# A change to a kernel

A Trainium2 kernel in Tile. Each change is traced through the code before it is run; then its result is given, and at the end why.

## The inputs

From the reference program:

~~~python
D_MODEL = 1024
BATCH = 1
SEQ = 512
DEPTH = 2
DEC_BATCH = 1
DEC_SEQ = 256
PAST_LEN = 128
A_GROUPS = ((128, 1), (512, 4), (2048, 16))
A_HEADS = 8
A_HEAD_DIM = 64
A_WIDTH = A_HEADS * A_HEAD_DIM
A_QKV_W = len(A_GROUPS) * A_WIDTH
B_HEADS = 4
B_DK = 128
B_DV = 256
B_KW = B_HEADS * B_DK
B_VW = B_HEADS * B_DV
B_GATE_RANK = 16
B_GATE_TAU = 16.0
B_CHUNK = 64
D_FF = 4 * D_MODEL
EPS = 1e-6
NEG = -1e30
IN_SPLITS = [A_QKV_W, A_QKV_W, A_QKV_W,
             B_KW, B_KW, B_VW, B_VW,
             B_GATE_RANK, B_GATE_RANK,
             D_MODEL, D_MODEL]
IN_COLS = int(sum(IN_SPLITS))
IN_SPLIT_POINTS = [int(c) for c in np.cumsum(IN_SPLITS)[:-1]]
kernel_name = "hybrid_dilated_gla_encoder"
_drawn_inputs = setup_inputs
def setup_inputs(seed: int = 0) -> dict:
    key = jax.random.key(seed)
    ks = jax.random.split(key, 16)
    f32 = jnp.float32
    def nrm(k, shape, scale):
        return jax.random.normal(k, shape, f32) * scale
    return {
        "x_prompt": nrm(ks[0], (BATCH, SEQ, D_MODEL), 1.0),
        "x_sample": nrm(ks[1], (DEC_BATCH, DEC_SEQ, D_MODEL), 1.0),
        "norm_mix_g": 1.0 + nrm(ks[2], (DEPTH, D_MODEL), 0.02),
        "w_in": nrm(ks[3], (DEPTH, D_MODEL, IN_COLS), D_MODEL ** -0.5),
        "gla_w_gate_fwd": nrm(ks[4], (DEPTH, B_GATE_RANK, B_KW), B_GATE_RANK ** -0.5),
        "gla_b_gate_fwd": nrm(ks[5], (DEPTH, B_KW), 0.1),
        "gla_w_gate_bwd": nrm(ks[6], (DEPTH, B_GATE_RANK, B_KW), B_GATE_RANK ** -0.5),
        "gla_b_gate_bwd": nrm(ks[7], (DEPTH, B_KW), 0.1),
        "gla_norm_g": 1.0 + nrm(ks[8], (DEPTH, B_DV), 0.02),
        "w_branch_a": nrm(ks[9], (DEPTH, A_WIDTH, D_MODEL), A_WIDTH ** -0.5),
        "w_branch_b": nrm(ks[10], (DEPTH, B_VW, D_MODEL), B_VW ** -0.5),
        "w_out": nrm(ks[11], (DEPTH, D_MODEL, D_MODEL), D_MODEL ** -0.5),
        "norm_ffn_g": 1.0 + nrm(ks[12], (DEPTH, D_MODEL), 0.02),
        "w_ff1": nrm(ks[13], (DEPTH, D_MODEL, D_FF), D_MODEL ** -0.5),
        "w_ff2": nrm(ks[14], (DEPTH, D_FF, D_MODEL), D_FF ** -0.5),
        "final_norm_g": 1.0 + nrm(ks[15], (D_MODEL,), 0.02),
    }
def setup_inputs(seed=0):
    import zlib
    import numpy as np
    out = dict(_drawn_inputs(seed))
    spreads = {}
    factors = {'norm_mix_g': 2.862,
     'gla_b_gate_fwd': 3.953,
     'gla_b_gate_bwd': 4.224,
     'gla_norm_g': 6.832,
     'final_norm_g': 8.11,
     'norm_ffn_g': 8.0}
    for name, (base, spread) in spreads.items():
        noise = np.random.default_rng([zlib.crc32(name.encode()), seed]).standard_normal(out[name].shape)
        drawn = base * np.exp(spread * noise) if base else spread * noise
        out[name] = __import__('jax').numpy.asarray(drawn.astype(out[name].dtype))
    for name, factor in factors.items():
        out[name] = (out[name] * factor).astype(out[name].dtype)
    return out
~~~

## The kernel

This version passes the check below. Parts that the changes do not touch are left out, as marked.

~~~python
from collections import deque
from contextlib import ExitStack
import numpy as np
import concourse.bass as bass
import concourse.tile as tile
from concourse import mybir
from concourse._compat import with_exitstack
F32 = mybir.dt.float32
F32R = mybir.dt.float32r
U8 = mybir.dt.uint8
AF = mybir.ActivationFunctionType
ALU = mybir.AluOpType
DM = 1024
SEQ = 512
DEC = 256
T = SEQ + DEC
DEPTH = 2
EPS = 1e-6
BIG = 1e30
NT = T // 128
NK = DM // 128
C_VA = 3072
# ... lines 23 to 26 left out
C_GL = 7680
C_GA = 7712
C_GB = 8736
SPLITS = ((0, SEQ), (SEQ, DEC))
V_SLICES = tuple((i * 264, min(264, 1568 - i * 264)) for i in range(6))
SLOPES = np.exp2(np.float32(-8.0) * np.arange(1, 25, dtype=np.float32) / np.float32(24)).astype(np.float32)
def shape_constants():
# ... lines 34 to 39 left out
    same = (p[None, :] % 4) == (p[:, None] % 4)
    half = (p[None, :] // 64) == (p[:, None] // 64)
# ... lines 42 to 66 left out
def encoder(ctx: ExitStack, tc: tile.TileContext, a, y_prompt, y_sample):
    nc = tc.nc
    PS = bass.MemoryType.PSUM
    cst = ctx.enter_context(tc.tile_pool(name="cst", bufs=1))
    big = ctx.enter_context(tc.tile_pool(name="big", bufs=36))
    wraw = ctx.enter_context(tc.tile_pool(name="wraw", bufs=2))
    wsp = ctx.enter_context(tc.tile_pool(name="wsp", bufs=6))
# ... lines 74 to 77 left out
    drm = ctx.enter_context(tc.tile_pool(name="drm", bufs=1, space=bass.MemoryType.DRAM))
    scope = {}
    def b3(name, dt=F32, shape=(128, T)):
        return big.tile(list(shape), dt, tag="b3", name=name)
    def s1(name, dt=F32, shape=(128, 256)):
        return scope["s1"].tile(list(shape), dt, tag="s1", name=name)
    def k2(name, dt, tag="k2"):
        return scope[tag].tile([128, 2, 256], dt, tag=tag, name=name)
    def st(name, shape):
        return stp.tile(list(shape), F32, tag=name, name=name)
    def pm(name, shape=(128, 512)):
        return pmx.tile(list(shape), F32, tag="pm", name=name)
    def sub(out, x, hi):
        nc.vector.tensor_tensor(out, x, hi.bitcast(F32), op=ALU.subtract)
# ... lines 92 to 99 left out
    ident = cst.tile([128, 128], F32, name="ident")
    nc.vector.tensor_copy(ident, mats1[:, 256:384])
    ones = cst.tile([128, 128], F32, name="ones")
# ... lines 103 to 105 left out
    gmix = cst.tile([128, DEPTH, NK], F32, name="gmix")
    gffn = cst.tile([128, DEPTH, NK], F32, name="gffn")
# ... lines 108 to 110 left out
    qsc = cst.tile([128, 4, 2], F32, name="qsc")
# ... lines 112 to 114 left out
    glT = cst.tile([98, T], F32R, name="glT")
    wgate = cst.tile([98, 1024], F32R, name="wgate")
    v_dram = drm.tile([T, 1536], F32, name="v_dram")
    o_dram = drm.tile([T, 4, 132], F32, name="o_dram")
    x_dram = drm.tile([DM, T], F32, name="x_dram")
# ... lines 120 to 122 left out
    def wunit(parts, nk, nco):
        raw = wraw.tile([128, nk, nco], F32, tag="raw", name="raw")
        c = 0
        for src, n in parts:
            nc.sync.dma_start(out=raw[:, :, c:c + n], in_=src.rearrange("(k p) c -> p k c", p=128))
            c += n
        hi = wsp.tile([128, nk, nco], F32R, tag="w", name="whi")
        lo = wsp.tile([128, nk, nco], F32R, tag="w", name="wlo")
        nc.scalar.copy(hi, raw)
        sub(lo, raw, hi)
        return hi, lo
    def passes(hi, lo, xh, xl):
        return ((hi, xh), (hi, xl), (lo, xh))
    stream = deque()
    pending = deque()
    current = []
    def add(makers, body):
        entry = {"makers": list(makers), "units": [], "body": body}
        stream.append(entry)
        pending.extend((entry, m) for m in entry["makers"])
    def make_units(entry, ahead):
        while pending and (len(entry["units"]) < len(entry["makers"]) or ahead > 0):
            if len(entry["units"]) == len(entry["makers"]):
# ... lines 146 to 151 stand in the diff
                if not stream:
                    return None
                entry = stream.popleft()
                make_units(entry, 1)
                current.append(entry["body"](entry["units"]))
            try:
                return next(current[0])
            except StopIteration:
                current.clear()
    def run_dense():
        while dense_piece() is not None:
            pass
    def weave(steps, total):
        done = 0.0
        for i, step in enumerate(steps):
            step()
            while done < total * (i + 1) / len(steps):
                t = dense_piece()
                if t is None:
                    break
                done += t
# ... lines 173 to 178 left out
    def feat_tile(unit, ci, x, t0, n, i, evac):
        hi, lo = unit
        acc = pac.tile([128, 512], F32, tag="acc", name="acc")
# ... lines 182 to 187 left out
    def feat_dense(w, c0, x, evac, ncol=128, stagger=0, between=None):
        nkt = len(x)
        per = 8 // nkt
        head = ncol // 128 - stagger
        def maker(i, m):
            return lambda: wunit([(w[:nkt * 128, c0 + i * 128:c0 + (i + m) * 128], m * 128)], nkt, m * 128)
        def body(i):
            def f(units):
                for ci in range(per):
                    for t0, n in SPLITS:
                        yield from feat_tile(units[0], ci, x, t0, n, i + ci, evac)
            return f
        for i in range(0, head, per):
            add([maker(i, per)], body(i))
        if stagger:
            def f(units):
                for t0, n in SPLITS:
                    for i, u in enumerate(units):
# ... lines 206 to 214 stand in the diff
                    hi, lo = units[k // 4]
                    return [(y[:, bs], w[:, k % 4, :]) for w, y in passes(hi, lo, *x[k])]
                yield from mm_group(acc, nco, NK, operands, 3 * nco / 2400)
                evac(b, acc)
# ... lines 219 to 242 stand in the diff
        nc.vector.tensor_tensor(t, r, r, op=ALU.mult)
# ... lines 244 to 260 stand in the diff
        hi, lo = alloc_hi("sph", F32R), alloc_lo("spl2", F32R)
# ... lines 262 to 282 stand in the diff
        vsA = b3("vsA", shape=(128, 5, 128))
        vsB = b3("vsB", shape=(128, 3, 128))
        v1, v2 = b3("v1", shape=(128, NT, 128)), b3("v2", shape=(128, NT, 128))
        vd = v_dram
        for g, vv in ((1, v1), (2, v2)):
            cg = g * 512 + c
            nc.sync.dma_start(out=vv[:, 0:4, :], in_=vd[0:SEQ, cg:cg + 128].rearrange("(i r) c -> i r c", r=4))
            src = vd[SEQ:T, cg:cg + 128].rearrange("(i t r) c -> r i t c", t=2, r=2)
            for rr in range(2):
                nc.sync.dma_start(out=vv[rr * 64:(rr + 1) * 64, 4:6, :], in_=src[rr])
        for vv, t0, n in ((vsA, 0, SEQ), (vsB, SEQ, DEC)):
# ... lines 294 to 298 left out
        o0 = b3("o0", shape=(128, NT, 128))
        s0 = st("s0", (128, 2, NT, 2))
        def unit(kind, b):
            lo, hi = 0, 256
            if kind == 0:
                lo = 64 if b in (0, 4) else 0
                hi = 192 if b in (3, 5) else 256
            c0, kx = (lo, 128), (128 - lo, hi - 128)
            bs = slice(b * 128, (b + 1) * 128)
            oh = oht.tile([128, 132], F32, tag="oh", name="oh") if kind else None
            pr = []
            pT = []
            def scores():
                sp = pm("sp", (128, 2, 256))
                for hh in range(2):
                    pb = slice(hh * 64, hh * 64 + 64)
                    if kind == 0:
# ... lines 316 to 326 stand in the diff
                    t = s1("t")
                    nc.vector.tensor_tensor_reduce(out=t[:, lo:hi], in0=sp[:, hh, lo:hi], in1=bt[:, lo:hi], op0=ALU.add,
                                                   op1=ALU.min, scale=slope, scalar=3e38, accum_out=nm)
                    nc.scalar.activation(t[:, lo:hi], t[:, lo:hi], AF.Exp, bias=nm, scale=-1.0, accum_out=ls)
                    pr.append(t)
            def transposes():
                pt = pm("pt", (128, 2, 2, 128))
                for hh in range(2):
                    for g in range(2):
                        nc.tensor.transpose(pt[0:kx[g], g, hh, :], pr[hh][:, c0[g]:c0[g] + kx[g]], ident)
                for g in range(2):
                    t = s1("ptx", shape=(128, 2, 128))
                    pT.append(t)
                    (nc.vector.tensor_copy if g else nc.scalar.copy)(t[0:kx[g]], pt[0:kx[g], g])
            def values():
                op = pm("op", (128, 2, 64))
                for hh in range(2):
                    hc = slice(hh * 64, hh * 64 + 64)
                    vs, bl = (vsA, b) if b < 4 else (vsB, b - 4)
                    for g in range(2):
                        v = vs[0:kx[g], bl + g, hc] if kind == 0 else (v1, v2)[g][:, b, hc]
                        nc.tensor.matmul(op[:, hh, :], pT[g][0:kx[g], hh, :], v, start=(g == 0), stop=(g == 1))
                nc.vector.tensor_copy(oh[:, 0:128] if kind else o0[:, b, :], op.rearrange("p a b -> p (a b)"))
                if kind == 1:
# ... lines 351 to 357 left out
        def combine():
# ... lines 359 to 374 left out
            for i, t in ((0, o0), (1, on)):
# ... lines 376 to 378 left out
                nc.vector.tensor_tensor(tv, tv, ev.to_broadcast([128, 2 * NT, 64]), op=ALU.mult)
            nc.vector.tensor_tensor(o0, o0, on, op=ALU.add)
        def finish():
            mt = b3("mt")
            for t0, n in SPLITS:
                tp = pm("tp")
                for j in range(n // 128):
                    nc.tensor.transpose(tp[:, j * 128:(j + 1) * 128], o0[:, t0 // 128 + j, :], ident)
                nc.vector.tensor_copy(mt[:, t0:t0 + n], tp[:, :n])
            nc.sync.dma_start(out=ma_dram[p * 128:(p + 1) * 128, :], in_=mt)
        return skewed([unit(kind, b) for kind in (1, 0) for b in range(NT)], 1) + [combine, finish]
    def skewed(stages, lag):
        n = len(stages[0])
        out = []
        for i in range(len(stages) + lag * (n - 1)):
            for j in reversed(range(n)):
# ... lines 395 to 431 stand in the diff
        need_kd = ((0, 1, 2, 4), (1, 2, 3, 5))
        kdh, kdl, qi, att, state, os = {}, {}, {}, {}, {}, {}
        dec = st("dec", (128, 2, NT))
        ssum = st("ssum", (128, NT))
        ktok = b3("ktok", shape=(128, NT, 128))
        mt = [b3("mbt") for _ in range(2)]
        def vv(b):
            i, j = divmod(b, 3)
            return vh[i][:, j, :], vl[i][:, j, :]
        def k_tokens():
            for t0, n in SPLITS:
                tp = pm("tp")
                for j in range(n // 128):
                    nc.tensor.transpose(tp[:, j * 128:(j + 1) * 128], kt[:, t0 + j * 128:t0 + (j + 1) * 128], ident)
                nc.scalar.copy(ktok[:, t0 // 128:(t0 + n) // 128, :], tp[:, :n].rearrange("p (b c) -> p b c", c=128))
        def pair(b):
# ... lines 448 to 458 left out
            def decays(d):
# ... lines 460 to 474 left out
                last = 127 if d == 0 else 0
# ... lines 476 to 505 left out
        sums = {}
        def carry(d, b, nxt):
            def f():
                up = pm("up", (128, 256))
                for i, (x, y) in enumerate(passes(kdh[d, b], kdl[d, b], *vv(b))):
                    nc.tensor.matmul(up, x, y, start=(i == 0), stop=(i == 2))
                sn = s1("sn")
                prev = sums.pop((d, b), None)
                if prev is None:
                    nc.vector.tensor_copy(sn, up)
                else:
                    nc.vector.scalar_tensor_tensor(sn, prev, dec[:, d, b:b + 1], up, op0=ALU.mult, op1=ALU.add)
                sums[d, nxt] = sn
                sh, sl = s1("sh", F32R), s1("sl", F32R)
                nc.scalar.copy(sh, sn)
                sub(sl, sn, sh)
                state[d, nxt] = sh, sl
            return f
        def output(b):
            def f():
                op = pm("go", (128, 256))
                mm = list(passes(*att.pop(b), *vv(b)))
                for d in range(2):
                    if (d, b) in state:
                        mm += passes(*qi.pop((d, b)), *state.pop((d, b)))
                for i, (x, y) in enumerate(mm):
                    nc.tensor.matmul(op, x, y, start=(i == 0), stop=(i == len(mm) - 1))
                o = s1("o")
                nc.vector.tensor_copy(o, op)
                sq = s1("osq")
                nc.scalar.activation(sq, o, AF.Square, accum_out=ssum[:, b:b + 1])
                os[b] = o
            return f
        rs = []
        def scale():
# ... lines 541 to 544 left out
        def finish(b):
            def f():
                tp = pm("tp", (128, 2, 2, 128))
                for j in range(2):
                    i, jj = divmod(b + j, 3)
                    o = os[b + j]
                    nc.vector.scalar_tensor_tensor(o, o, rs[0][:, b + j:b + j + 1], gt[i][:, jj, :],
                                                   op0=ALU.mult, op1=ALU.mult)
                    for f in range(2):
                        nc.tensor.transpose(tp[:, f, j, :], o[:, f * 128:(f + 1) * 128], ident)
                for f in range(2):
                    dst = mt[f][:, b * 128:(b + 2) * 128]
                    src = tp[:, f].rearrange("p j c -> p (j c)")
                    nc.scalar.copy(dst, src) if f else nc.vector.tensor_copy(dst, src)
            return f
        def store():
            for f in range(2):
                nc.sync.dma_start(out=mb_dram[(2 * hd + f) * 128:(2 * hd + f + 1) * 128, :], in_=mt[f])
        (l4, a4, b4, t4), (l2, a2, b2, t2), (l0, a0, b0, t0) = (pair(b) for b in (4, 2, 0))
        return [l4, k_tokens, l2, a4, b4, l0, a2, t4, b2, carry(1, 5, 4), carry(0, 4, 5), a0, t2, b0, output(4),
# ... lines 565 to 598 stand in the diff
            cs = slice(i * 128, (i + 1) * 128)
            for r0 in (0, 32, 64):
                nc.sync.dma_start(out=raw[r0 + i * 16:r0 + (i + 1) * 16, :, cs], in_=a[w][l].rearrange("r (h c) -> r h c", h=4))
            for r0 in (96, 97):
                nc.sync.dma_start(out=raw[r0:r0 + 1, :, cs], in_=a[bs][l:l + 1].rearrange("o (h c) -> o h c", h=4))
# ... lines 604 to 669 stand in the diff
        ffp = ffn.enter_context(tc.tile_pool(name=f"ffp{l}", bufs=15))
        def f3(name, dt=F32, shape=(128, T)):
            return ffp.tile(list(shape), dt, tag="f3", name=name)
        sgb = []
        def gate_b(k):
# ... lines 675 to 681 stand in the diff
            gate_b(k)
        def evac(k, t0, n, acc):
            s = ta[k][:, t0:t0 + n]
            nc.vector.scalar_tensor_tensor(s, s, 1.0, acc[:, :n], op0=ALU.add, op1=ALU.mult)
        feat_dense(a["w_branch_a"][l], 0, xa, evac, ncol=DM)
        run_dense()
        xb = [split_from(mb_dram, k, f3 if k < 7 else b3, b3) for k in range(NK)]
        for k in range(4, NK):
            gate_b(k)
        mg = []
        def evac(k, t0, n, acc):
            s = sgb[k][:, t0:t0 + n]
            nc.vector.scalar_tensor_tensor(s, s, 1.0, acc[:, :n], op0=ALU.add, op1=ALU.mult)
            nc.vector.tensor_tensor(s, s, ta[k][:, t0:t0 + n], op=ALU.add)
            if len(mg) <= k:
                mg.append((b3("mgh", F32R), b3("mgl", F32R)))
            mh, ml = mg[k]
            nc.scalar.copy(mh[:, t0:t0 + n], s)
            sub(ml[:, t0:t0 + n], s, mh[:, t0:t0 + n])
        feat_dense(a["w_branch_b"][l], 0, xb, evac, ncol=DM)
        run_dense()
        xT = []
        for k in range(NK):
# ... lines 705 to 773 stand in the diff
def kernel(**inputs):
    import concourse.bacc as bacc
    from concourse.bass_utils import run_bass_kernel_spmd
    nc = bacc.Bacc("TRN2", target_bir_lowering=False, num_devices=1)
    arrays, args = {}, {}
    given = {n: np.ascontiguousarray(np.asarray(inputs[n])) for n in _INS}
    given.update(shape_constants())
    for name, v in given.items():
        arrays[f"in_{name}"] = v
        args[name] = nc.dram_tensor(f"in_{name}", v.shape, mybir.dt.from_np(v.dtype), kind="ExternalInput").ap()
    y_prompt = nc.dram_tensor("y_prompt", (1, SEQ, DM), F32, kind="ExternalOutput").ap()
    y_sample = nc.dram_tensor("y_sample", (1, DEC, DM), F32, kind="ExternalOutput").ap()
    with tile.TileContext(nc) as tc:
        encoder(tc, args, y_prompt, y_sample)
    r = run_bass_kernel_spmd(nc, [arrays], core_ids=[0])
    return r.results[0]["y_prompt"], r.results[0]["y_sample"]
~~~

## The check

Each version is built for the chip and then run in the instruction-level simulator with its race detector on. The run must end, and the outputs must be finite and agree with the reference within bounds. A version can fail by a data race, a semaphore race, a deadlock, NaN or inf, wrong values, a read of memory that it has not written, or a refusal by the build. The simulator fills memory that was never written with NaN and refuses most reads of bytes that still belong to an earlier tile. Tile gives a tile its slot at its first write; tiles of one tag take their slots in the order in which the code first writes them, while other ready work may be reordered; a deadlock over slots is found when the kernel is built.

## Change 1, to the kernel above

~~~diff
--- before.py
+++ after.py
@@ -146,6 +146,9 @@
                 ahead -= 1
             e, m = pending.popleft()
             e["units"].append(m())
+    def prefetch():
+        if stream:
+            make_units(stream[0], 0)
     def dense_piece():
         while True:
             if not current:
@@ -206,9 +209,9 @@
                         yield from feat_tile(u, 0, x, t0, n, head + i, evac)
                     between(t0, n)
             add([maker(head + i, 1) for i in range(stagger)], f)
-    def tok_dense(parts_of, nco, x, evac):
+    def tok_dense(parts_of, nco, x, evac, order=tuple(range(NT))):
         def f(units):
-            for b in range(NT):
+            for b in order:
                 acc = pac.tile([128, 512], F32, tag="acc", name="acc")
                 bs = slice(b * 128, (b + 1) * 128)
                 def operands(k):
@@ -219,24 +222,42 @@
                 yield 3 * nco / 2400
         add([lambda u=u: wunit(parts_of(u), 4, nco) for u in range(2)], f)
     class Norm:
-        def __init__(self, tmp=b3):
-            self.tmp = tmp
-            self.acc = {t0: b3("nacc", shape=(128, n)) for t0, n in SPLITS}
-        def add(self, k, xt, t0, n):
+        def __init__(self, g, lo=b3, tmp=b3, tokens=False):
+            self.g, self.lo, self.tmp, self.tokens = g, lo, tmp, tokens
+            self.h = [None] * NK
+            self.acc = {}
+            self.r = self.rt = self.rh = None
+        def add(self, k, x, t0, n):
+            if self.h[k] is None:
+                self.h[k] = b3("hh", F32R), (self.lo if k < 6 else b3)("hl", F32R)
+            hh, hl = (y[:, t0:t0 + n] for y in self.h[k])
+            g = self.g[:, k:k + 1]
+            nc.scalar.activation(hh, x, AF.Copy, scale=g)
+            nc.vector.scalar_tensor_tensor(hl, x, g, hh.bitcast(F32), op0=ALU.mult, op1=ALU.subtract)
             if k == 0:
-                nc.scalar.activation(self.acc[t0], xt[:, t0:t0 + n], AF.Square)
-                return
-            sq = self.tmp("sq", shape=(128, n))
-            nc.scalar.activation(sq, xt[:, t0:t0 + n], AF.Square)
-            nc.vector.tensor_tensor(self.acc[t0], self.acc[t0], sq, op=ALU.add)
-        def rstd(self, t0, n):
+                self.acc[t0] = b3("nacc", shape=(128, n))
+                nc.scalar.activation(self.acc[t0], x, AF.Square)
+            else:
+                sq = self.tmp("sq", shape=(128, n))
+                nc.scalar.activation(sq, x, AF.Square)
+                nc.vector.tensor_tensor(self.acc[t0], self.acc[t0], sq, op=ALU.add)
+        def finish(self, t0, n):
+            if self.r is None:
+                self.r = b3("nr")
+                if self.tokens:
+                    self.rt, self.rh = st("rt", (128, NT)), st("rh", (128, NT))
             ss = pm("ss")
             nc.tensor.matmul(ss[:, :n], ones, self.acc[t0], start=True, stop=True)
             v = self.tmp("nv", shape=(128, n))
             nc.vector.tensor_scalar(v, ss[:, :n], 1.0 / DM, EPS, op0=ALU.mult, op1=ALU.add)
-            r = self.tmp("nr", shape=(128, n))
-            inv_sqrt(v, r, self.tmp("nt", shape=(128, n)))
-            return r
+            inv_sqrt(v, self.r[:, t0:t0 + n], self.tmp("nt", shape=(128, n)))
+            if self.tokens:
+                tp = pm("tp", (128, 4, 128))
+                for j in range(n // 128):
+                    nc.tensor.transpose(tp[:, j, :], self.r[:, t0 + j * 128:t0 + (j + 1) * 128], ident)
+                bs = slice(t0 // 128, (t0 + n) // 128)
+                nc.vector.tensor_copy(self.rt[:, bs], tp[:, 0:n // 128, 0])
+                nc.vector.tensor_scalar(self.rh[:, bs], self.rt[:, bs], 0.5, None, op0=ALU.mult)
     def inv_sqrt(v, r, t):
         nc.scalar.activation(t, v, AF.Ln)
         nc.scalar.activation(r, t, AF.Exp, scale=-0.5)
@@ -244,17 +265,9 @@
         nc.vector.tensor_tensor(t, t, v, op=ALU.mult)
         nc.vector.tensor_scalar(t, t, -0.5, 1.5, op0=ALU.mult, op1=ALU.add)
         nc.vector.tensor_tensor(r, r, t, op=ALU.mult)
-    class Normed:
-        def __init__(self, lo=b3):
-            self.h = [(b3("hh", F32R), (lo if k < 6 else b3)("hl", F32R)) for k in range(NK)]
-        def part(self, xT, norm, g, t0, n):
-            r = norm.rstd(t0, n)
-            for k in range(NK):
-                t = norm.tmp("ht", shape=(128, n))
-                nc.vector.scalar_tensor_tensor(t, xT[k][:, t0:t0 + n], g[:, k:k + 1], r, op0=ALU.mult, op1=ALU.mult)
-                hh, hl = (x[:, t0:t0 + n] for x in self.h[k])
-                nc.scalar.copy(hh, t)
-                sub(hl, t, hh)
+    def gate(out, x, r):
+        nc.vector.tensor_tensor(out, x, r, op=ALU.mult)
+        nc.scalar.activation(out, out, AF.Tanh, scale=0.5)
     def split_from(dram, k, alloc_hi, alloc_lo):
         x = b3("spl")
         nc.sync.dma_start(out=x, in_=dram[k * 128:(k + 1) * 128, :])
@@ -262,21 +275,23 @@
         nc.scalar.copy(hi, x)
         sub(lo, x, hi)
         return hi, lo
-    def attention_dense(p, w_in, h):
+    def attention_dense(p, w_in, nm):
         q, k = [None] * 3, [None] * 3
         for g in (1, 2, 0):
             for which, lst in ((0, q), (1, k)):
                 def evac(ci, t0, n, acc, g=g, which=which, lst=lst):
                     if t0 == 0:
                         lst[g] = b3("qk")
-                    o, i = lst[g][:, t0:t0 + n], acc[:, :n]
+                    o, i, r = lst[g][:, t0:t0 + n], acc[:, :n], nm.r[:, t0:t0 + n]
                     if g:
-                        o, i = o.rearrange("p (r i) -> p r i", r=4), i.rearrange("p (i r) -> p r i", r=4)
+                        o = o.rearrange("p (r i) -> p r i", r=4)
+                        i, r = (y.rearrange("p (i r) -> p r i", r=4) for y in (i, r))
                     if which == 0:
-                        nc.vector.tensor_scalar(o, i, qsc[:, p, min(g, 1):min(g, 1) + 1], None, op0=ALU.mult)
+                        nc.vector.scalar_tensor_tensor(o, i, qsc[:, p, min(g, 1):min(g, 1) + 1], r,
+                                                       op0=ALU.mult, op1=ALU.mult)
                     else:
-                        nc.scalar.copy(o, i)
-                feat_dense(w_in, which * 1536 + g * 512 + p * 128, h, evac)
+                        nc.vector.tensor_tensor(o, i, r, op=ALU.mult)
+                feat_dense(w_in, which * 1536 + g * 512 + p * 128, nm.h, evac)
         return q, k
     def attention_steps(p, q, k):
         c = p * 128
@@ -316,11 +331,14 @@
                         k0 = b * 128 - 64
                         nc.tensor.matmul(sp[:, hh, lo:hi], q[0][pb, bs], k[0][pb, k0 + lo:k0 + hi],
                                          start=True, stop=True)
-                        nm, ls = s0[:, 0, b, hh:hh + 1], s0[:, 1, b, hh:hh + 1]
                     else:
                         for g in (1, 2):
                             nc.tensor.matmul(sp[:, hh, (g - 1) * 128:g * 128], q[g][pb, bs], k[g][pb, bs],
                                              start=True, stop=True)
+                for hh in range(2):
+                    if kind == 0:
+                        nm, ls = s0[:, 0, b, hh:hh + 1], s0[:, 1, b, hh:hh + 1]
+                    else:
                         nm, ls = oh[:, 128 + hh:129 + hh], oh[:, 130 + hh:131 + hh]
                     bt = dist[:, 0 if kind == 0 else (1 if b < 4 else 2), :]
                     slope = float(SLOPES[(0 if kind == 0 else 8) + 2 * p + hh])
@@ -395,37 +413,40 @@
                 if 0 <= i - lag * j < len(stages):
                     out.append(stages[i - lag * j][j])
         return out
-    def gla_dense(hd, w_in, h, gn):
+    def gla_dense(hd, w_in, nm, gn):
         qk = {}
         vh, vl, gt = [], [], []
         def evac_qk(ci, t0, n, acc, c0):
             if t0 == 0:
                 qk[c0] = b3("gqk")
             o = qk[c0][:, t0:t0 + n]
+            r = nm.r[:, t0:t0 + n]
             if c0 == C_QB:
-                nc.vector.tensor_scalar(o, acc[:, :n], 128.0 ** -0.5, None, op0=ALU.mult)
+                nc.vector.scalar_tensor_tensor(o, acc[:, :n], 128.0 ** -0.5, r, op0=ALU.mult, op1=ALU.mult)
             else:
-                nc.scalar.copy(o, acc[:, :n])
+                nc.vector.tensor_tensor(o, acc[:, :n], r, op=ALU.mult)
         def evac_v(b, acc):
             i, j = divmod(b, 3)
             if j == 0:
                 vh.append(b3("vh", F32R, (128, 3, 256)))
                 vl.append(b3("vl", F32R, (128, 3, 256)))
-            nc.scalar.copy(vh[i][:, j, :], acc[:, 0:256])
-            sub(vl[i][:, j, :], acc[:, 0:256], vh[i][:, j, :])
+            r = nm.rt[:, b:b + 1]
+            nc.scalar.activation(vh[i][:, j, :], acc[:, 0:256], AF.Copy, scale=r)
+            nc.vector.scalar_tensor_tensor(vl[i][:, j, :], acc[:, 0:256], r, vh[i][:, j, :].bitcast(F32),
+                                           op0=ALU.mult, op1=ALU.subtract)
         def evac_r(b, acc):
             i, j = divmod(b, 3)
             if j == 0:
                 gt.append(b3("gt", F32, (128, 3, 256)))
             th = s1("th")
-            nc.scalar.activation(th, acc[:, 0:256], AF.Tanh, scale=0.5)
+            nc.scalar.activation(th, acc[:, 0:256], AF.Tanh, scale=nm.rh[:, b:b + 1])
             nc.vector.scalar_tensor_tensor(th, th, 1.0, acc[:, 0:256], op0=ALU.add, op1=ALU.mult)
-            nc.vector.tensor_tensor(gt[i][:, j, :], th, gn, op=ALU.mult)
+            nc.vector.scalar_tensor_tensor(gt[i][:, j, :], th, nm.rt[:, b:b + 1], gn, op0=ALU.mult, op1=ALU.mult)
         for c0 in (C_QB, C_KB):
-            feat_dense(w_in, c0 + hd * 128, h, lambda ci, t0, n, acc, c0=c0: evac_qk(ci, t0, n, acc, c0))
+            feat_dense(w_in, c0 + hd * 128, nm.h, lambda ci, t0, n, acc, c0=c0: evac_qk(ci, t0, n, acc, c0))
         for c0, evac in ((C_VB, evac_v), (C_RB, evac_r)):
             tok_dense(lambda u, c0=c0: [(w_in[u * 512:(u + 1) * 512, c0 + hd * 256:c0 + (hd + 1) * 256], 256)],
-                      256, h, evac)
+                      256, nm.h, evac)
         return qk, vh, vl, gt
     def gla_steps(hd, qk, vh, vl, gt):
         qt, kt = qk[C_QB], qk[C_KB]
@@ -565,34 +586,108 @@
                 output(5), carry(1, 3, 2), t0, carry(0, 0, 1), carry(1, 2, 1), carry(0, 1, 2),
                 carry(1, 1, 0), carry(0, 2, 3), output(1), output(0), output(2), output(3),
                 scale, finish(0), finish(2), finish(4), store]
+    class Last:
+        def __init__(self, xT):
+            self.xT = xT
+            self.x = [b3("xt") for _ in range(NK)]
+            self.fs = st("fs", (128, NT, 4))
+        def at(self, b, u):
+            i, j = divmod(4 * b + u, 3)
+            return self.x[i][:, j * 256:(j + 1) * 256]
+        def to_tokens(self, b, i):
+            tp = pm("tp")
+            for k in range(4):
+                nc.tensor.transpose(tp[:, k * 128:(k + 1) * 128], self.xT[4 * i + k][:, b * 128:(b + 1) * 128], ident)
+            for j in range(2):
+                nc.scalar.copy(self.at(b, 2 * i + j), tp[:, j * 256:(j + 1) * 256])
+        def add(self, b, acc, u, c):
+            x = self.at(b, u)
+            nc.vector.tensor_tensor(x, x, acc[:, 0:256], op=ALU.add)
+            if c < 3:
+                return
+            if (b, u) == (0, 0):
+                self.g = [b3("gfin", shape=(128, 512)) for _ in range(2)]
+                for i in range(2):
+                    nc.sync.dma_start(out=self.g[i], in_=a["final_norm_g"].rearrange("(o d) -> o d", o=1)
+                                      [:, i * 512:(i + 1) * 512].to_broadcast([128, 512]))
+            sq = b3("xsq", shape=(128, 256))
+            nc.scalar.activation(sq, x, AF.Square, accum_out=self.fs[:, b, u:u + 1])
+            nc.vector.tensor_tensor(x, x, self.g[u // 2][:, u % 2 * 256:u % 2 * 256 + 256], op=ALU.mult)
+            if u < 3:
+                return
+            s2, v, r, t = st("f2", (128, 2)), st("fv", (128, 1)), st("fr", (128, 1)), st("ft", (128, 1))
+            nc.vector.tensor_tensor(s2, self.fs[:, b, 0:2], self.fs[:, b, 2:4], op=ALU.add)
+            nc.vector.tensor_tensor(v, s2[:, 0:1], s2[:, 1:2], op=ALU.add)
+            nc.vector.tensor_scalar(v, v, 1.0 / DM, EPS, op0=ALU.mult, op1=ALU.add)
+            inv_sqrt(v, r, t)
+            dst, row = (y_prompt, b) if b < 4 else (y_sample, b - 4)
+            dst = dst.rearrange("o s d -> (o s) d")[row * 128:(row + 1) * 128, :]
+            for i in range(4):
+                y = self.at(b, i)
+                if i % 2:
+                    nc.scalar.activation(y, y, AF.Copy, scale=r)
+                else:
+                    nc.vector.tensor_scalar(y, y, r, None, op0=ALU.mult)
+                nc.sync.dma_start(out=dst[:, i * 256:(i + 1) * 256], in_=y)
     xT = [b3("xT") for _ in range(NK)]
-    norm = Norm()
-    xin = [(a["x_prompt"].rearrange("o s d -> (o s) d"), 0, SEQ), (a["x_sample"].rearrange("o s d -> (o s) d"), SEQ, DEC)]
-    for src, t0, n in xin:
-        rows = []
-        for j in range(n // 128):
-            for half in range(2):
-                t = b3("xin", shape=(128, 512))
+    def load_x(src, t0, n, nm):
+        rows = {}
+        for half in range(2):
+            for j in range(n // 128):
+                t = rows[j, half] = b3("xin", shape=(128, 512))
                 nc.sync.dma_start(out=t, in_=src[j * 128:(j + 1) * 128, half * 512:(half + 1) * 512])
-                rows.append(t)
         for k in range(NK):
             tp = pm("tp")
             for j in range(n // 128):
-                nc.tensor.transpose(tp[:, j * 128:(j + 1) * 128], rows[2 * j + k // 4][:, (k % 4) * 128:(k % 4 + 1) * 128], ident)
+                nc.tensor.transpose(tp[:, j * 128:(j + 1) * 128], rows[j, k // 4][:, (k % 4) * 128:(k % 4 + 1) * 128], ident)
+            nm.add(k, tp[:, :n], t0, n)
             nc.vector.tensor_copy(xT[k][:, t0:t0 + n], tp[:, :n])
-            norm.add(k, xT[k], t0, n)
-    nh = Normed()
-    for t0, n in SPLITS:
-        nh.part(xT, norm, gmix[:, 0, :], t0, n)
+        nm.finish(t0, n)
+    def spill(k):
+        nc.sync.dma_start(out=x_dram[k * 128:(k + 1) * 128, :], in_=xT[k])
+    norm = Norm(gmix[:, 0, :], tokens=True)
+    load_x(a["x_sample"].rearrange("o s d -> (o s) d"), SEQ, DEC, norm)
     for l in range(DEPTH):
         w_in = a["w_in"][l]
         mixers = ExitStack()
         scope["s1"] = mixers.enter_context(tc.tile_pool(name=f"sml{l}", bufs=33))
         scope["k2"] = mixers.enter_context(tc.tile_pool(name=f"smk{l}", bufs=4))
         scope["lr"] = mixers.enter_context(tc.tile_pool(name=f"slr{l}", bufs=2))
-        for k in range(NK):
-            nc.sync.dma_start(out=x_dram[k * 128:(k + 1) * 128, :], in_=xT[k])
-        h = nh.h
+        h = norm.h
+        nm = norm
+        for c0, nco in V_SLICES[::-1]:
+            nv = min(nco, 1536 - c0)
+            def parts(u, c0=c0, nco=nco, nv=nv):
+                rows = slice(u * 512, (u + 1) * 512)
+                out = [(w_in[rows, C_VA + c0:C_VA + c0 + nv], nv)]
+                return out + ([(w_in[rows, C_GL:C_GL + 32], 32)] if nv < nco else [])
+            def evac(b, acc, c0=c0, nco=nco, nv=nv):
+                t = s1("vst") if nco <= 256 else b3("vst", shape=(128, 264))
+                r = nm.rt[:, b:b + 1]
+                if b % 2:
+                    nc.scalar.activation(t[:, :nco], acc[:, :nco], AF.Copy, scale=r)
+                else:
+                    nc.vector.tensor_scalar(t[:, :nco], acc[:, :nco], r, None, op0=ALU.mult)
+                nc.sync.dma_start(out=v_dram[b * 128:(b + 1) * 128, c0:c0 + nv], in_=t[:, :nv])
+                if nv == nco:
+                    return
+                gx = s1("gx", F32R, (128, 128))
+                gl = t[:, nv:nco]
+                nc.scalar.copy(gx[:, 0:32], gl)
+                sub(gx[:, 32:64], gl, gx[:, 0:32])
+                nc.vector.tensor_copy(gx[:, 64:96], gx[:, 0:32].bitcast(F32))
+                nc.vector.tensor_copy(gx[:, 96:98], ones[:, 0:2])
+                tp = pm("tp")
+                nc.tensor.transpose(tp[0:98, 0:128], gx[:, 0:98].bitcast(F32), ident)
+                nc.vector.tensor_copy(glT[:, b * 128:(b + 1) * 128], tp[0:98, 0:128])
+            tok_dense(parts, nco, h, evac, order=(4, 5, 0, 1, 2, 3) if l == 0 else tuple(range(NT)))
+        prefetch()
+        if l == 0:
+            load_x(a["x_prompt"].rearrange("o s d -> (o s) d"), 0, SEQ, norm)
+            for k in range(NK):
+                spill(k)
+        for _ in range(6 * NK):
+            dense_piece()
         raw = wraw.tile([98, 4, 256], F32, tag="raw", name="graw")
         nc.vector.memset(raw, 0.0)
         for i, (w, bs) in enumerate((("gla_w_gate_fwd", "gla_b_gate_fwd"), ("gla_w_gate_bwd", "gla_b_gate_bwd"))):
@@ -604,66 +699,50 @@
         rawf = raw.rearrange("p h c -> p (h c)")
         nc.scalar.copy(wgate, rawf)
         sub(wgate[64:97, :], rawf[64:97, :], wgate[64:97, :])
-        for c0, nco in V_SLICES[::-1]:
-            nv = min(nco, 1536 - c0)
-            def parts(u, c0=c0, nco=nco, nv=nv):
-                rows = slice(u * 512, (u + 1) * 512)
-                out = [(w_in[rows, C_VA + c0:C_VA + c0 + nv], nv)]
-                return out + ([(w_in[rows, C_GL:C_GL + 32], 32)] if nv < nco else [])
-            def evac(b, acc, c0=c0, nco=nco, nv=nv):
-                t = s1("vst")if nco <= 256 else b3("vst", shape=(128, 264))
-                nc.scalar.copy(t[:, :nv], acc[:, :nv]) if b % 2 else nc.vector.tensor_copy(t[:, :nv], acc[:, :nv])
-                nc.sync.dma_start(out=v_dram[b * 128:(b + 1) * 128, c0:c0 + nv], in_=t[:, :nv])
-                if nv == nco:
-                    return
-                gx = s1("gx", F32R, (128, 128))
-                gl = acc[:, nv:nco]
-                nc.scalar.copy(gx[:, 0:32], gl)
-                sub(gx[:, 32:64], gl, gx[:, 0:32])
-                nc.vector.tensor_copy(gx[:, 64:96], gx[:, 0:32].bitcast(F32))
-                nc.vector.tensor_copy(gx[:, 96:98], ones[:, 0:2])
-                tp = pm("tp")
-                nc.tensor.transpose(tp[0:98, 0:128], gx[:, 0:98].bitcast(F32), ident)
-                nc.vector.tensor_copy(glT[:, b * 128:(b + 1) * 128], tp[0:98, 0:128])
-            tok_dense(parts, nco, h, evac)
-        for _ in range(6 * NK):
-            dense_piece()
-        def decay_step(b, i):
+        zs = {}
+        def decay_start(b, i):
             z = pm("z")
             nc.tensor.matmul(z, glT[:, b * 128:(b + 1) * 128], wgate[:, i * 512:(i + 1) * 512], start=True, stop=True)
             e = k2("le", F32).rearrange("p a c -> p (a c)")
             nc.scalar.activation(e, z, AF.Abs)
             nc.scalar.activation(e, e, AF.Exp, scale=-1.0)
+            zs[b, i] = z, e
+        def decay_end(b, i):
+            z, e = zs.pop((b, i))
             nc.scalar.activation(e, e, AF.Ln, bias=1.0)
             nc.vector.scalar_tensor_tensor(e, z, 0.0, e, op0=ALU.min, op1=ALU.subtract)
             nc.sync.dma_start(out=la_dram[b * 128:(b + 1) * 128, i * 512:(i + 1) * 512], in_=e)
-        weave([lambda b=b, i=i: decay_step(b, i) for b in range(NT) for i in range(2)], 70)
+        steps = []
+        for b in range(0, NT, 2):
+            for f in (decay_start, decay_end):
+                steps += [lambda f=f, b=b, i=i: f(b + i // 2, i % 2) for i in range(4)]
+        weave(steps, 70)
         gn = cst.tile([128, 256], F32, tag="gn", name="gn")
         nc.sync.dma_start(out=gn, in_=a["gla_norm_g"][l:l + 1, :].to_broadcast([128, 256]))
         nc.vector.tensor_scalar(gn, gn, 0.5, None, op0=ALU.mult)
-        qk = attention_dense(0, w_in, h)
+        qk = attention_dense(0, w_in, nm)
         run_dense()
         for p in range(4):
             steps = attention_steps(p, *qk)
             if p < 3:
-                qk = attention_dense(p + 1, w_in, h)
+                qk = attention_dense(p + 1, w_in, nm)
             else:
-                gd = gla_dense(0, w_in, h, gn)
-            weave(steps, 46)
+                gd = gla_dense(0, w_in, nm, gn)
+            weave(steps, 44)
             run_dense()
         ta = []
         for hd in range(4):
             steps = gla_steps(hd, *gd)
             if hd < 3:
-                gd = gla_dense(hd + 1, w_in, h, gn)
+                gd = gla_dense(hd + 1, w_in, nm, gn)
             else:
                 for k in range(NK):
                     def evac(ci, t0, n, acc, k=k):
                         if t0 == 0:
                             ta.append(b3("sga"))
-                        nc.scalar.activation(ta[k][:, t0:t0 + n], acc[:, :n], AF.Tanh, scale=0.5)
+                        gate(ta[k][:, t0:t0 + n], acc[:, :n], nm.r[:, t0:t0 + n])
                     feat_dense(w_in, C_GA + k * 128, h, evac)
-            weave(steps, 46)
+            weave(steps, 44)
             run_dense()
         mixers.close()
         ffn = ExitStack()
@@ -675,7 +754,7 @@
             def evac(ci, t0, n, acc):
                 if t0 == 0:
                     sgb.append(f3("sgb"))
-                nc.scalar.activation(sgb[k][:, t0:t0 + n], acc[:, :n], AF.Tanh, scale=0.5)
+                gate(sgb[k][:, t0:t0 + n], acc[:, :n], nm.r[:, t0:t0 + n])
             feat_dense(w_in, C_GB + k * 128, h, evac)
         xa = [split_from(ma_dram, k, f3, f3) for k in range(4)]
         for k in range(4):
@@ -705,69 +784,52 @@
             t = f3("xT")
             nc.sync.dma_start(out=t, in_=x_dram[k * 128:(k + 1) * 128, :])
             xT.append(t)
-        norm = Norm()
-        def evac(k, t0, n, acc, xT=xT, norm=norm):
+        fnorm = Norm(gffn[:, l, :], lo=f3)
+        def evac(k, t0, n, acc, xT=xT, fnorm=fnorm):
             x = xT[k][:, t0:t0 + n]
             nc.vector.scalar_tensor_tensor(x, acc[:, :n], 0.5, x, op0=ALU.mult, op1=ALU.add)
-            norm.add(k, xT[k], t0, n)
-        fh = Normed(f3)
-        feat_dense(a["w_out"][l], 0, mg, evac, ncol=DM, stagger=3,
-                   between=lambda t0, n: fh.part(xT, norm, gffn[:, l, :], t0, n))
+            fnorm.add(k, x, t0, n)
+            if k == NK - 1:
+                fnorm.finish(t0, n)
+        feat_dense(a["w_out"][l], 0, mg, evac, ncol=DM)
         run_dense()
-        h = fh.h
         last = l == DEPTH - 1
-        norm = None if last else Norm(f3)
+        norm = None if last else Norm(gmix[:, l + 1, :], tmp=f3, tokens=True)
         for c in range(4):
             hid = []
             for k in range(8):
                 hid.append([None, None])
-                def evac(ci, t0, n, acc, k=k, hid=hid):
+                def evac(ci, t0, n, acc, k=k, c=c, hid=hid):
                     if t0 == 0:
-                        hid[k][:] = b3("hih", F32R), b3("hil", F32R)
+                        hid[k][:] = b3("hih", F32R), (f3 if last and c and k >= 4 else b3)("hil", F32R)
                     hh, hl = (y[:, t0:t0 + n] for y in hid[k])
-                    r = b3("rl", shape=(128, n))
-                    nc.scalar.activation(r, acc[:, :n], AF.Relu)
-                    nc.vector.tensor_tensor(r, r, acc[:, :n], op=ALU.mult)
+                    r = f3("rl", shape=(128, n))
+                    nc.vector.scalar_tensor_tensor(r, acc[:, :n], 0.0, fnorm.r[:, t0:t0 + n], op0=ALU.max, op1=ALU.mult)
+                    nc.scalar.activation(r, r, AF.Square)
                     nc.scalar.copy(hh, r)
                     sub(hl, r, hh)
-                feat_dense(a["w_ff1"][l], c * 1024 + k * 128, h, evac)
+                feat_dense(a["w_ff1"][l], c * 1024 + k * 128, fnorm.h, evac)
             def evac2(k, t0, n, acc, xT=xT, c=c, norm=norm):
                 x = xT[k][:, t0:t0 + n]
                 nc.vector.tensor_tensor(x, x, acc[:, :n], op=ALU.add)
                 if c == 3 and norm is not None:
-                    norm.add(k, xT[k], t0, n)
+                    norm.add(k, x, t0, n)
+                    if t0:
+                        spill(k)
+                    if k == NK - 1:
+                        norm.finish(t0, n)
             w2 = a["w_ff2"][l][c * 1024:(c + 1) * 1024, :]
-            if c == 3 and not last:
-                nh = Normed()
-                feat_dense(w2, 0, hid, evac2, ncol=DM, stagger=3,
-                           between=lambda t0, n: nh.part(xT, norm, gmix[:, l + 1, :], t0, n))
-            else:
+            if not last:
                 feat_dense(w2, 0, hid, evac2, ncol=DM)
+                continue
+            if c == 0:
+                out = Last(xT)
+                weave([lambda b=b, i=i: out.to_tokens(b, i) for b in range(NT) for i in range(2)], 40)
+            for u in range(4):
+                tok_dense(lambda v, u=u, w2=w2: [(w2[v * 512:(v + 1) * 512, u * 256:(u + 1) * 256], 256)], 256, hid,
+                          lambda b, acc, u=u, c=c: out.add(b, acc, u, c))
         run_dense()
         ffn.close()
-    gfin = [b3("gfin", shape=(128, 512)) for _ in range(2)]
-    for i in range(2):
-        nc.sync.dma_start(out=gfin[i], in_=a["final_norm_g"].rearrange("(o d) -> o d", o=1)[:, i * 512:(i + 1) * 512].to_broadcast([128, 512]))
-    fs = st("fs", (128, NT, 2))
-    for b in range(NT):
-        xs = []
-        for i in range(2):
-            tp = pm("tp")
-            for k in range(4):
-                nc.tensor.transpose(tp[:, k * 128:(k + 1) * 128], xT[4 * i + k][:, b * 128:(b + 1) * 128], ident)
-            xt = b3("xt", shape=(128, 512))
-            nc.vector.tensor_copy(xt, tp)
-            sq = b3("xsq", shape=(128, 512))
-            nc.scalar.activation(sq, xt, AF.Square, accum_out=fs[:, b, i:i + 1])
-            xs.append(xt)
-        v, r, t = st("fv", (128, 1)), st("fr", (128, 1)), st("ft", (128, 1))
-        nc.vector.tensor_tensor(v, fs[:, b, 0:1], fs[:, b, 1:2], op=ALU.add)
-        nc.vector.tensor_scalar(v, v, 1.0 / DM, EPS, op0=ALU.mult, op1=ALU.add)
-        inv_sqrt(v, r, t)
-        dst = (y_prompt.rearrange("o s d -> (o s) d"), b) if b < 4 else (y_sample.rearrange("o s d -> (o s) d"), b - 4)
-        for i in range(2):
-            nc.vector.scalar_tensor_tensor(xs[i], xs[i], r, gfin[i], op0=ALU.mult, op1=ALU.mult)
-            nc.sync.dma_start(out=dst[0][dst[1] * 128:(dst[1] + 1) * 128, i * 512:(i + 1) * 512], in_=xs[i])
 _INS = ["x_prompt", "x_sample", "norm_mix_g", "w_in", "gla_w_gate_fwd", "gla_b_gate_fwd", "gla_w_gate_bwd",
         "gla_b_gate_bwd", "gla_norm_g", "w_branch_a", "w_branch_b", "w_out", "norm_ffn_g", "w_ff1", "w_ff2",
         "final_norm_g"]
~~~

### Trace

1. Hunks, in order.
- `prefetch`: makes the weight units of `stream[0]` (tags `raw`, `w`).
- `tok_dense`: gains `order`.
- `Norm`: `add` writes `hh`, `hl` = x·g unnormalised, and squares; `finish` writes `r` (b3), `rt`, `rh` (st), uses `pm` "ss", "tp".
- `Normed` removed; `gate` added.
- `attention_dense`: evacuations multiply by `nm.r`.
- `scores`: all matmuls into `sp` first, then a second `hh` loop of reduces.
- `gla_dense`: evacuations use `nm.r`, `nm.rt`, `nm.rh`.
- `Last`, `load_x`, `spill` added; V slices moved ahead of the `wgate` build; `gl` read from `t`.
- `decay_step` split into `decay_start`/`decay_end` (tags `pm`, `k2`); weave totals 44.
- FFN: `fnorm`, `f3` for "rl" and some "hil", final norm folded into `Last.add`.

2. `Norm` arithmetic. r is per token, so (x·g)W·r equals (x·r·g)W. The feature-major `acc` of `feat_tile` takes `nm.r[:, t0:t0 + n]`. The `ones` matmul puts the column sum on all partitions, provided `ones` is all 1; its fill is left out. For g ≠ 0, `acc` and `r` share the rearrange "p (i r) -> p r i", so tokens match. `tp[:, j, 0]` after the transpose is r of token t0+128j+p: columns 4:6 of `rt` for the sample, 0:4 for the prompt. `evac_r` gives (tanh(0.5·r·acc)+1)·acc·r·gn, the old value with r·acc. relu(acc)·r squared equals relu(r·acc)² as r > 0.

3. First writes in layer 0. `load_x(sample)` writes `h[k][:, 512:768]`, `r[:, 512:768]`, `rt[:, 4:6]`. `tok_dense` only queues; `prefetch` makes two units and runs no body. `load_x(prompt)` fills columns 0:512 before the first `dense_piece()`. `spill(k)` follows both `tensor_copy(xT[k]...)` writes. With order (4,5,0,1,2,3), the first entry (c0=1320, nco=248, nv=216) writes `t[:, :248]` and reads `gl = t[:, 216:248]`, inside the 256 columns of `s1`. The piece count 48 is unchanged and so is the number of blocks, so the order does not alter which blocks are done; `mm_group` is left out.

4. Operand legality. `nm.add(k, tp[:, :n], ...)` hands ScalarE and VectorE a PSUM `x`; the `scalar_tensor_tensor` has x in PSUM, `g` a pointer scalar, `hh` in SBUF. The Trainium skill, "PSUM — Partial Sum Buffer", allows VectorE one PSUM tensor input, pointer scalars not counted. Every new VectorE line has at most `acc` or `tp` in PSUM. All inputs start at partition 0. ScalarE and VectorE both read `tp`; Tile serialises two engines on one bank within a tile.

5. `scores`. The matmuls for hh=0 use `pb` 0:64, those for hh=1 use 64:128: two row tiles. `sp` is (128, 2, 256) fp32, 2048 bytes, one bank. Before, `tensor_tensor_reduce` read `sp[:, 0, lo:hi]` between them, and bank serialisation made the hh=1 matmul wait for that VectorE read, which waited for the hh=0 matmul. After the hunk the program order is matmul(hh=0), matmul(hh=1), reduce, reduce; the removed interleaving took that wait with it.

6. Does anything else order them? First unit, kind=1, b=0: `sp[:, 0, 0:128]` and `sp[:, 0, 128:256]` from rows 0:64, then `sp[:, 1, 0:128]` from rows 64:128, issued back to back. The columns are disjoint, and two TensorE instructions get queue order only. The Trainium skill, "TensorE: Matmul & The Clock Gate", states that matmuls in different row groups run concurrently, a few ns apart. The PSUM page states that different row tiles may not access one bank together, and that such writes of one tiling mode into one bank × quadrant raise a collision. Both outputs cover partitions 0:128. Nothing waits between them: a PSUM bank conflict in the first `scores` of layer 0, p=0, and in every unit after, kind=0 included. Weaved dense pieces come only between steps, not inside `scores`.

7. Decay steps. For b=0: `decay_start` for (0,0), (0,1), (1,0), (1,1), then four `decay_end`. Four "le" tiles are live, equal to `bufs=4` of `k2`. Four `z` tiles, one bank each, are live until `decay_end` reads them. The `bufs` of `pmx` is left out; with fewer than four, the fourth `z` would wait for `decay_end(0,0)`, and its ScalarE `Abs` precedes that `Ln` in program order only, which Tile may reorder. `decay_end(0,0)` allocates nothing, so no cycle follows from the printed lines, unless a weaved evacuation holds `pm`; only the first V entry uses it.

8. Tag `b3`, 36 slots, at `load_x(sample)`: `xin` 4, then up to `xT` 8, `h` 16, `nacc` 1, `r` 1, `nv`/`nt` 2: about 30 once `xin` frees. At `load_x(prompt)`: held 8+16+1 = 25, `xin` 8 gives 33, `nacc` 34, `sq` 35, then `nv`, `nt` after `xin` frees. Fits. The "vst" b3 tiles come later in program order.

9. FFN slots. At `w_out`: `mg` 16, `hh` 8, `hl` 2 (k=6,7), `nacc` 2, `sq`, `r`, `nv`, `nt`, plus `nm.r` dead by then: about 32 of 36; `ta` and `xb` are dead. `f3`: `xT` 8 + `hl` 6 = 14 of 15, one left for "rl". Layer 0, c=3: `fnorm.h` 10 dies after the ff1 entries; `hid` 16 + next `h` 16 + `nacc` 2 + `r` 1 = 35; `sq` uses `f3`. `per`=1 with eight k-tiles, so both splits run per k, `nacc` for both at k=0. Last layer: `Last.x` 8, `fnorm.h` 10, `fnorm.r` 1, `hid` c=0 16: 35. For c ≥ 1, `hid` takes 12 b3 and 4 `f3`, with `xT` freed by `to_tokens`; `gfin` 2 and `xsq` 1 arrive at c=3 after `fnorm.h` dies. Tight, but no cycle shown.

10. `Last`. `at(b, u)`: index 4b+u from 0 to 23, tile 0..7, slice j·256 within 768. `to_tokens(b, i)` writes u = 2i, 2i+1; the weave at c=0 completes all twelve in program order before the c=0 `tok_dense` entries are queued. At c=3, entries run u=0..3 with b=0..5 inside, so (0,0) loads `self.g` first and `fs[:, b, 0:4]` is full at u=3. Squares are taken before the multiply by g. `hid` is bound per c. Layer-0 `evac2` spills `xT[k]` at t0=512, after both halves; the earlier read of `x_dram` is ordered by the DRAM tile.

11. Weighing. The arithmetic, first writes and operands close in steps 2 to 4 and 10. The slot counts of steps 7 to 9 are tight and would fail at build time, but only possibly. Step 6 holds on every schedule: two row-tile matmuls write the one bank of `sp` with no wait between. The forecast is a PSUM bank conflict reported in the first `scores` of layer 0.

Verdict before the run: it fails with a data race (chance of passing: 30 in 100).

### Result

The version failed with a data race.

~~~text
PsumBankConflict: PSUM bank conflict (core 0): PE WRITE(sp_1994) and the earlier PE WRITE(sp_1994) both use PSUM bank 5, partitions 0-31, and nothing orders them: the earlier instruction is PE instruction #1228 and engine PE is only synchronized with PE instructions through #1154. PSUM collision: two Tensor Engine matmuls from different row tiles (stationary operands at SBUF partitions 0 and 64, tiling mode 64x128) write the same PSUM bank quadrant (partitions 0-127 and 0-127) without ordering. The PE array runs different row tiles of one tiling mode concurrently; on trn2 this is NRT error 1004 (PSUM_COLLISION) at 4 or more fp32 columns per matmul and silently wrong sums at 1-2 columns.
Prior Instruction I-1996 :  PE Matmult out=[dt.float32@sp_1994_set+128:[[512, 128], [1, 128]]] in=[dt.float32@qk_1830_set:[[768, 64], [1, 128]], dt.float32@qk_1771_set:[[768, 64], [1, 128]]] start_tensor_calc=True stop_tensor_calc=True tile_size=(64, 128) tile_position=(0, 0) 
Current Instruction I-1997 :  PE Matmult out=[dt.float32@sp_1994_set+256:[[512, 128], [1, 128]]] in=[dt.float32@qk_1712_set+49152:[[768, 64], [1, 128]], dt.float32@qk_1653_set+49152:[[768, 64], [1, 128]]] start_tensor_calc=True stop_tensor_calc=True tile_size=(64, 128) tile_position=(64, 0) 
~~~

## Trying a fix

Step 6 of the trace found this fault. I-1996 and I-1997 are its hh=0 and hh=1 matmuls into `sp_1994`, bank 5, tile positions (0, 0) and (64, 0), with PE only synchronized with PE instructions through #1154. The repair must part the two row tiles: one PSUM tile per head keeps the grouped matmuls.

~~~diff
--- before.py
+++ after.py
@@ -325,14 +325,14 @@
             pT = []
             def scores():
-                sp = pm("sp", (128, 2, 256))
+                sp = [pm("sp", (128, 256)) for _ in range(2)]
                 for hh in range(2):
                     pb = slice(hh * 64, hh * 64 + 64)
                     if kind == 0:
                         k0 = b * 128 - 64
-                        nc.tensor.matmul(sp[:, hh, lo:hi], q[0][pb, bs], k[0][pb, k0 + lo:k0 + hi],
+                        nc.tensor.matmul(sp[hh][:, lo:hi], q[0][pb, bs], k[0][pb, k0 + lo:k0 + hi],
                                          start=True, stop=True)
                     else:
                         for g in (1, 2):
-                            nc.tensor.matmul(sp[:, hh, (g - 1) * 128:g * 128], q[g][pb, bs], k[g][pb, bs],
+                            nc.tensor.matmul(sp[hh][:, (g - 1) * 128:g * 128], q[g][pb, bs], k[g][pb, bs],
                                              start=True, stop=True)
                 for hh in range(2):
@@ -344,5 +344,5 @@
                     slope = float(SLOPES[(0 if kind == 0 else 8) + 2 * p + hh])
                     t = s1("t")
-                    nc.vector.tensor_tensor_reduce(out=t[:, lo:hi], in0=sp[:, hh, lo:hi], in1=bt[:, lo:hi], op0=ALU.add,
+                    nc.vector.tensor_tensor_reduce(out=t[:, lo:hi], in0=sp[hh][:, lo:hi], in1=bt[:, lo:hi], op0=ALU.add,
                                                    op1=ALU.min, scale=slope, scalar=3e38, accum_out=nm)
                     nc.scalar.activation(t[:, lo:hi], t[:, lo:hi], AF.Exp, bias=nm, scale=-1.0, accum_out=ls)
~~~

Each head now writes its own bank, and both matmuls of one head share a row tile, so no two row tiles meet unordered. A later tile in either bank waits for the reduce. The new risk is a second `pm` slot per unit: `scores` needs two at once, likely available since the build accepted four `z` tiles. Each is freed inside the same step, so no slot cycle follows. A value error or race in the later parts, not yet reached by the run, remains possible. Chance of passing: 83 in 100.

The patched version passed the check.

The run confirms that one `sp` tile per head removes the conflict and that the pools still fit; the patched version was not run on a chip. The patch cures the fault and keeps all matmuls ahead of the reduces. It gives up one more `pm` slot while `scores` runs. The forecast's "the build accepted four `z` tiles" does not give the `bufs` of `pmx`, which is left out. The printed code shows no other place to mend.

## Why change 1 failed

The deciding rule comes from the message and from the Trainium skill, "PSUM — Partial Sum Buffer", which agree: writes from different row tiles of one tiling mode into one bank and quadrant need ordering. Before the change, the VectorE read of `sp[:, 0, lo:hi]` inside the same loop ordered the two heads: Tile made it wait for the hh=0 matmuls and made the hh=1 matmuls wait for it, because all of them touch one bank of one tile.

A chip would be harmed too: the page reports error 1004 at 4 or more fp32 columns, and these write 128 (not run on a chip).

The trace in hindsight. Step 6 decided it, on the lost ordering found in step 5.

Steps 2, 3 and 7 rested on left-out lines: the fill of `ones`, `mm_group`, and the `bufs` of `pmx`. The first unit's `kind` and b=0 match the message: its operands start at column b * 128 = 0 (+49152 is 64 rows of 768). The message does not show p or the layer, so p=0 and layer 0 are only likely. The run reached the simulator, so the slot doubts of steps 7 to 9 raised no build deadlock. The patched version keeps those lines, the arithmetic and `Last` unchanged, and agrees with the reference in the simulator.

To carry over. When matmuls are regrouped ahead of their PSUM readers, check whether matmuls with no wait between them now take operands from different start partitions (row tiles) and write one bank and quadrant. The reader that was moved may have been the only ordering between them.
